# A change to a kernel

A Trainium2 kernel in raw Bass. Each change is traced through the code before it is run; then its result is given, and at the end why.

## The inputs

From the reference program:

~~~python
D_MODEL = 1024
BATCH = 1
SEQ = 256
DEPTH = 2
N_BRANCH = 4
HEAD_DIM = 64
BRANCH_WIDTH = D_MODEL // N_BRANCH
N_HEADS = BRANCH_WIDTH // HEAD_DIM
NORM_EPS = 1e-6
RW_DECAY_LORA = 64
RW_AAA_LORA = 64
RW_GATE_LORA = 128
RW_DECAY_SCALE = 0.606531
RW_LN_EPS = 64e-5
SB_BLOCK = 128
RET_CHUNK = 128
RET_GN_EPS = 1e-5
ROPE_BASE = 10000.0
CONV_WIDTH = 31
CONV_LN_EPS = 1e-5
D_FF = 2816
N_EXPERTS = 8
TOP_K = 2
D_FF_EXPERT = 1408
MOE_BLOCK = 256
RW_IN = 3 * BRANCH_WIDTH + RW_DECAY_LORA + RW_AAA_LORA + RW_GATE_LORA
SB_IN = 3 * BRANCH_WIDTH
RET_IN = 4 * BRANCH_WIDTH
CONV_IN = 2 * BRANCH_WIDTH
N_IN = RW_IN + SB_IN + RET_IN + CONV_IN
MIX_SPLITS = [RW_IN, RW_IN + SB_IN, RW_IN + SB_IN + RET_IN]
RW_SPLITS = [BRANCH_WIDTH, 2 * BRANCH_WIDTH, 3 * BRANCH_WIDTH,
             3 * BRANCH_WIDTH + RW_DECAY_LORA, 3 * BRANCH_WIDTH + RW_DECAY_LORA + RW_AAA_LORA]
DEPTH_2 = 1
N_HEADS_2 = 8
N_KV_GROUPS = 2
GROUP_SIZE = N_HEADS_2 // N_KV_GROUPS
CMP_STRIDE = 16
def setup_inputs(seed=0):
    out = dict(first_inputs(seed))
    for name, value in second_inputs(seed + 1).items():
        if name != "x":
            out[name + "_2"] = value
    return out
def setup_inputs(seed=0):
    import zlib
    import numpy as np
    out = dict(_drawn_inputs(seed))
    spreads = {}
    factors = {'rw_w2': 3.013,
     'rw_k_k': 15.136,
     'rw_ln_b': 8.0,
     'sb_q_norm': 3.072,
     'sb_k_norm': 2.737,
     'conv_b': 7.087,
     'conv_ln_b': 8.0,
     'q_norm_gain_2': 8.0,
     'k_norm_gain_2': 8.0,
     'cmp_b1_2': 8.0,
     'lru_ba_2': 64.0,
     'lru_bx_2': 45.236,
     'rel_bias_2': 5.845}
    for name, (base, spread) in spreads.items():
        noise = np.random.default_rng([zlib.crc32(name.encode()), seed]).standard_normal(out[name].shape)
        drawn = base * np.exp(spread * noise) if base else spread * noise
        out[name] = __import__('jax').numpy.asarray(drawn.astype(out[name].dtype))
    for name, factor in factors.items():
        out[name] = (out[name] * factor).astype(out[name].dtype)
    return out
~~~

## The kernel

This version passes the check below. Parts that the changes do not touch are left out, as marked.

~~~python
import concourse.bass as bass
import numpy as np
from concourse import mybir
F32 = mybir.dt.float32
U32 = mybir.dt.uint32
I32 = mybir.dt.int32
F32R = mybir.dt.float32r
ALU = mybir.AluOpType
ACT = mybir.ActivationFunctionType
AX = mybir.AxisListType
P = 128
T = 256
# ... lines 13 to 16 left out
RING = 11
HIS = 3
HD = 64
CH = 32
NCH = T // CH
# ... lines 22 to 25 left out
TAPS = 31
# ... lines 27 to 45 left out
PCOL = {}
# ... lines 47 to 55 left out
QCOL = {}
# ... lines 57 to 71 left out
EPS_COL = {"norm": 0, "sbq": 1, "rwln": 2, "gn": 3, "one": 4}
# ... lines 73 to 101 left out
    before = (same & (i[:, None] < i[None, :])).astype(np.float32)
    upto = (same & (i[:, None] <= i[None, :])).astype(np.float32)
# ... lines 104 to 106 left out
    put("eps", np.tile(np.array([NORM_EPS, NORM_EPS * HD, RW_LN_EPS, GN_EPS, 1.0, 0, 0, 0], np.float32), (P, 1)))
# ... lines 108 to 119 left out
    def done(self, engine, name=None, by=1):
        self.count[engine] += by
        if name:
            assert (self.section, name) not in self.steps, name
            self.steps[self.section, name] = (engine, self.count[engine])
        return self.sem[engine], by
    def after(self, name, section=None):
        engine, n = self.known[section or self.section, name] if self.known is not None else ("pe", 1)
        return self.sem[engine], n
def program(nc, dram, known):
    plan = Plan(nc, known)
    after, done = plan.after, plan.done
    blk_in = [nc.alloc_semaphore(f"block_in_slot{s}") for s in range(RING)]
    blk_used = nc.alloc_semaphore("blocks_used")
    sb = lambda name, *dims: nc.alloc_sbuf_tensor(name, [P, int(np.prod(dims))], F32)[:, :]
# ... lines 135 to 149 left out
    banks = {n: nc.alloc_psum_tensor(f"bank_{n}", [P, 512], F32)[:, :] for n in ("P0", "P1", "Z0", "Z1", "O", "C", "Y", "X")}
# ... lines 151 to 153 left out
    C = lambda name, i=0, n=None: col(cst, CCOL, name, i, n)
    eps = lambda name: C("eps", EPS_COL[name], 1)
# ... lines 156 to 204 left out
    cut.at = at
# ... lines 206 to 208 left out
    cut.at[0] = start + a * n
# ... lines 210 to 213 left out
    pe.matmul(out, hi, x_hi, start=start, stop=False, skip_group_check=True)
    pe.matmul(out, hi, x_lo, start=False, stop=False, skip_group_check=True)
    return pe.matmul(out, lo, x_hi, start=False, stop=stop, skip_group_check=True)
def load_blocks(env, sp, first, last):
    for n in range(first, last):
        if n >= RING:
            sp.wait_ge(env["blk_used"], n - RING + 1)
        sp.dma_start(env["ring"][:, n % RING, :], env["dram"]["stream"][n]).then_inc(env["blk_in"][n % RING], 16)
class Blocks:
# ... lines 223 to 225 left out
    def next(self):
        slot, r = (self.first + self.n) % RING, (self.first + self.n) // RING
        self.pe.wait_ge(self.env["blk_in"][slot], (r + 1) * 16)
        self.n += 1
        return self.env["ring"][:, slot, :]
    def col(self):
        return self.next().rearrange("p (k n) -> p k n", k=KD)
    def split(self, k=KD):
        slot, part = (self.first + self.n) % RING, self.splits % len(self.slots)
# ... lines 235 to 237 left out
        return (self.slots[part].rearrange("p (k n) -> p k n", k=k),
                self.env["ring_lo"][:, slot, :].rearrange("p (k n) -> p k n", k=k))
# ... lines 240 to 246 left out
class HiParts:
# ... lines 248 to 250 left out
        self.done = env["sem"]("blocks_hi_parts_written", section)
    def upto(self, count):
        env, a = self.env, self.a
        for i in range(self.n, min(count, len(self.blocks))):
            n = self.first + self.blocks[i]
            slot = n % RING
            a.wait_ge(env["blk_in"][slot], (n // RING + 1) * 16)
            if i >= len(self.slots):
                a.wait_ge(env["blk_used"], self.first + self.blocks[i - len(self.slots)] + 1)
            elif self.first:
                a.wait_ge(env["blk_used"], self.first)
            a.activation(self.slots[i % len(self.slots)], env["ring"][:, slot, :], ACT.Copy)\
             .then_inc(self.done, 1)
            self.n = i + 1
class LoParts:
# ... lines 266 to 269 left out
        self.done = env["sem"]("blocks_lo_parts_written", section)
    def upto(self, count):
        env, v = self.env, self.v
        for i in range(self.n, min(count, len(self.blocks))):
            slot = (self.first + self.blocks[i]) % RING
            v.wait_ge(self.hi_done, i + 1)
# ... lines 276 to 282 stand in the diff
    after, done, ident, C = env["after"], env["done"], env["ident"], env["C"]
    cut = carver(env)
    cut.at[0] = SPARE_AT
# ... lines 286 to 308 left out
def mix_section(env, layer):
    nc, dram, x, banks, h_hi, h_lo = (env[n] for n in ("nc", "dram", "x", "banks", "h_hi", "h_lo"))
    after, done, C, eps, ident, col, plan = (env[n] for n in ("after", "done", "C", "eps", "ident", "col", "plan"))
    first = MIX1_AT if layer else 0
    P0, P1, Z0, Z1, BO, BC, BY, BX = (banks[n] for n in ("P0", "P1", "Z0", "Z1", "O", "C", "Y", "X"))
    pair = lambda b: b.rearrange("p (j t) -> p j t", j=2)
    quad = lambda b: b.rearrange("p (j t) -> p j t", j=4)
    cut = carver(env)
    prm = env["params"][:, layer]
    R = lambda name, i=0, n=1: col(prm, PCOL, name, i, n)
# ... lines 319 to 321 left out
    KR = cut(2, NCH, 2, P)
    BK = cut(2, 2, NCH, P)
# ... lines 324 to 327 left out
    MT = cut(2, 4, P)
# ... lines 329 to 331 left out
    yT = MT[:, 0].rearrange("p a n -> p (a n)").rearrange("p (j t) -> p j t", j=2)
    cut.at[0] = region_at
# ... lines 334 to 337 left out
    cut.at[0] = max(cut.at[0], region_end)
# ... lines 339 to 343 left out
    rg, acc, scr = (cut(2, T) for _ in range(3))
# ... lines 345 to 348 left out
    assert cut.at[0] <= SPARE_AT, cut.at[0]
    cut.at[0] = SPARE_AT
    sbqn, sbkn = cut(2, T), cut(2, T)
# ... lines 352 to 358 stand in the diff
    mview = merged.rearrange("p k t -> p (k t)")
    rq, rkk, rqr, rkr = (mview[:, i * 512:(i + 1) * 512].rearrange("p (j t) -> p j t", j=2) for i in range(4))
    sqx = merged
# ... lines 362 to 368 left out
    def gpsimd(g):
# ... lines 370 to 372 left out
        if layer == 0:
            g.memset(KR, 0.0).then_inc(*done("pool"))
        g.memset(BK, 0.0).then_inc(*done("pool"))
        g.memset(u[:, :, 0:PAD], 0.0).then_inc(*done("pool", "zeroed"))
    def tensor(pe):
# ... lines 378 to 389 left out
        def project_values():
            for b in range(4):
                hi, lo = blocks.split(2)
                for i in range(2):
                    k = 2 * b + i
                    for a in range(TT2):
                        s = slice(a * P, (a + 1) * P)
                        mm = three_passes(pe, (P0, P1)[a], h_hi[:, k, s], h_lo[:, k, s], hi[:, i, :], lo[:, i, :],
# ... lines 398 to 403 left out
        for k in range(KD):
# ... lines 405 to 408 left out
            mm = pe.matmul(BX[:, 0:T], C("ones"), sqx[:, k, :], start=(k == 0), stop=(k == KD - 1))
        mm.then_inc(*done("pe", "ssx"))
        bank_of = [P0, P1]
        readers = {}
        def take(bank, reader):
            if bank.tensor.name in readers:
                pe.wait_ge(*after(readers[bank.tensor.name]))
            readers[bank.tensor.name] = reader
# ... lines 417 to 443 left out
        pe.matmul(BX, C("headones"), flat(scr), start=True, stop=True).then_inc(*done("pe", "kk_ss"))
        take(P0, "values_0")
        take(P1, "values_1")
# ... lines 447 to 456 left out
        pe.matmul(BC, C("headones"), flat(scr), start=True, stop=True).then_inc(*done("pe", "rkr_sum"))
# ... lines 458 to 463 left out
        take(BX, "sbq_rms")
        pe.wait_ge(*after("sbq_sq"))
        pe.matmul(BX, C("headones"), flat(sbo), start=True, stop=True).then_inc(*done("pe", "sbq_ss"))
        in_proj("conv_a")
        take(BX, "sbk_rms")
        pe.wait_ge(*after("sbk_sq"))
        pe.matmul(BX, C("headones"), flat(sbo), start=True, stop=True).then_inc(*done("pe", "sbk_ss"))
        in_proj("conv_b")
# ... lines 472 to 486 left out
        def apply(branch, y, ready):
            pe.wait_ge(*after(ready))
            w = [blocks.next(), blocks.next()]
            for q in range(4):
                bank = bank_of[turn[0] % 2]
                turn[0] += 1
                take(bank, f"applied_{branch}_{q}")
                for j in range(2):
                    d = 2 * q + j
                    for c in range(2):
                        mm = pe.matmul(bank[:, j * T:(j + 1) * T], w[c][:, d * P:(d + 1) * P], y[:, c, :],
                                       start=(c == 0), stop=(c == 1))
                        if c == 0:
                            blocks.release(mm)
                mm.then_inc(*done("pe", f"p_{branch}_{q}"))
            blocks.unreleased += 2
        def gram(c):
            z = Z0 if c % 2 == 0 else Z1
# ... lines 505 to 517 stand in the diff
            take(o, f"BK_{c}")
            for w in range(2):
                for j in range(2):
                    mm = pe.transpose(quad(o)[:, 2 * w + j, :], BK[:, w, j, c, :], ident)
# ... lines 522 to 526 left out
        def mt_of(g, k):
            return [G[:, 4 * g + i, 0, :] for i in range(4)] if k == 0 else [MT[:, k % 2, i, :] for i in range(4)]
        def squares(g, k):
# ... lines 530 to 535 left out
            for i in range(4):
                mm = pe.matmul(quad(BC)[:, i, :], mt[i], m[i], start=True, stop=True)
            mm.then_inc(*done("pe", f"p_M_{g}_{k}"))
            if k < 4:
                take(BX, f"MT_{g}_{k}")
                for i in range(4):
                    mm = pe.matmul(quad(BX)[:, i, :], m[i], mt[i], start=True, stop=True)
                mm.then_inc(*done("pe", f"p_MT_{g}_{k}"))
        def inverse(g, k):
# ... lines 545 to 547 left out
            for i in range(4):
                mm = pe.matmul(quad(BY)[:, i, :], M[:, k % 2, i, :], TI[:, 4 * g + i, :], start=True, stop=True)
# ... lines 550 to 585 left out
        take(Z1, "ret_std")
        pe.wait_ge(*after("ret_sq"))
        pe.matmul(Z1, C("headones"), flat(scr), start=True, stop=True).then_inc(*done("pe", "ret_ss"))
# ... lines 589 to 609 stand in the diff
            take(z, f"sb_sp_{hh}")
            pe.matmul(z[:, 0:T], sbk[b:b + HD, j, 0:P], sbq[b:b + HD, j, :], start=True, stop=False,
                      skip_group_check=True)
# ... lines 613 to 623 left out
        def scan_rhs(c):
            take(BC, f"rhs_{c}")
            if c:
                pe.wait_ge(*after(f"S_{c}"))
                for j in range(2):
                    pe.matmul(BC[:, 0:HD], KR[:, j, c, 0, :], S[:, c % 2, j, :], start=(j == 0), stop=False)
# ... lines 630 to 634 left out
        def scan_state(c):
            pe.wait_ge(*after(f"sa_{c}"))
            if c < NCH - 1:
                take(BC, f"S_{c + 1}")
                for j in range(2):
                    o = BC[:, (2 + j) * HD:(3 + j) * HD]
                    pe.matmul(o, BK[:, 0, j, c, :], sa, start=True, stop=False)
                    mm = pe.matmul(o, BK[:, 1, j, c, :], Vst[:, c, :], start=False, stop=True)
                mm.then_inc(*done("pe", f"p_S_{c + 1}"))
            y = BY[:, c * HD:(c + 1) * HD]
            if c:
                for j in range(2):
                    pe.matmul(y, KR[:, j, c, 1, :], S[:, c % 2, j, :], start=(j == 0), stop=False)
# ... lines 648 to 666 left out
        stream = gate_stream()
        def gate_products(count):
            for _ in range(count):
                next(stream)
# ... lines 671 to 675 left out
        for c in range(NCH):
            hh = c // 2
            scan_rhs(c)
# ... lines 679 to 692 stand in the diff
            take(bank, f"yT_{a}")
            pe.wait_ge(*after("yn"))
            for i in range(4):
                mm = pe.transpose(bank[0:HD, i * P:(i + 1) * P], yst[:, 4 * a + i, :], ident)
            mm.then_inc(*done("pe", f"p_yT_{a}"))
        gate_products(16)
        apply("rw", gg, "rw_out")
# ... lines 700 to 718 left out
        for q in range(4):
            pe.wait_ge(*after(f"sqx2_{q}"))
            for j in range(2):
                mm = pe.matmul(Z0[:, 0:T], C("ones"), sqx2[:, 2 * q + j, :], start=(q + j == 0), stop=(q + j == 4))
# ... lines 723 to 725 left out
    def scalar(a):
        def link(ins, name=None):
            ins.then_inc(*done("act", name))
            a.wait_ge(plan.sem["act"], plan.count["act"])
        def act(out, in_, func, name=None, **kw):
            link(a.activation(out, in_, func, **kw), name)
        hi = HiParts(env, a, first, MIX_SPLIT)
        if layer == 0:
            a.wait_ge(env["sem"]("early_constants_in", "load"), 16)
        act(small[:, 16:17], C("ones", 0, 1), ACT.Sqrt)
        for q in range(4):
            a.wait_ge(*(after(f"x_{q}", "dense") if layer else after(f"x_{2 * q + 1}", "load")))
            act(sqx[:, 2 * q:2 * q + 2, :], x[:, 2 * q:2 * q + 2, :], ACT.Square, f"sqx_{q}")
        hi.upto(2)
        a.wait_ge(*after("ssx"))
        act(az[:, 0:T], BX[:, 0:T], ACT.Sqrt, "x_rms", scale=1.0 / D, bias=eps("norm"))
# ... lines 742 to 747 left out
        for q in range(4):
            hi.upto(2 * q + 4)
            a.wait_ge(*after(f"p_rw_raw{q}"))
            act(praw[:, 2 * q:2 * q + 2, 1:T + 1], pair((P0, P1)[q % 2]), ACT.Copy, f"rw_raw{q}")
        hi.upto(10)
        a.wait_ge(*after("kkr"))
        act(scr, kk, ACT.Square, "kk_sq")
        hi.upto(12)
        a.wait_ge(*after("p_sbq_raw"))
        act(sbq, pair(P0), ACT.Copy, "sbq_raw")
        act(sbo, sbq, ACT.Square, "sbq_sq")
        act(pm[0:64, 4, :], pm[0:64, 4, :], ACT.Tanh, "lora_w_in")
        act(pm[:, 5, :], pm[:, 5, :], ACT.Tanh, "lora_g_th", scale=0.5)
        hi.upto(14)
        a.wait_ge(*after("p_sbk_raw"))
        act(sbk, pair(P1), ACT.Copy, "sbk_raw")
        a.wait_ge(*after("w0h"))
        a.wait_ge(*after("lora_w"))
        for j in range(2):
            act(sig[:, j, :], Z0[:, j * T:(j + 1) * T], ACT.Tanh, "thw" if j else None, scale=0.5, bias=w0h[:, j:j + 1])
        a.wait_ge(*after("lora_a"))
        for j in range(2):
            act(av[:, j, :], Z1[:, j * T:(j + 1) * T], ACT.Tanh, "tha" if j else None, scale=0.5,
                bias=w0h[:, 2 + j:3 + j])
        a.wait_ge(*after("kk_ss"))
        act(kn, pair(BX), ACT.Sqrt, "kk_norm")
        hi.upto(15)
        a.wait_ge(*after("cum"))
        act(eP, cumL, ACT.Exp, scale=-RW_SCALE)
        act(eN, cumL, ACT.Exp, scale=RW_SCALE)
        act(eM, prev, ACT.Exp, "decays", scale=-RW_SCALE)
        hi.upto(17)
        for i in range(2):
            a.wait_ge(*after(f"p_values_{i}"))
            act(values[:, :, i, :], pair((P0, P1)[i]), ACT.Copy, f"values_{i}")
        a.wait_ge(*after("lora_g"))
        act(gg, pair(BO), ACT.Copy, "g")
        for i, (name, out, b) in enumerate((("rq_raw", rq, P0), ("rk_raw", rkk, P1), ("rg", rg, P0))):
# ... lines 786 to 788 left out
        act(acc, rg, ACT.Tanh, "rg_th", scale=0.5)
        a.wait_ge(*after("sbq_ss"))
        act(sbqn, pair(BX), ACT.Sqrt, "sbq_rms", bias=eps("sbq"))
        act(sbo, sbk, ACT.Square, "sbk_sq")
        hi.upto(26)
        a.wait_ge(*after("p_conv_a"))
        act(u[:, :, PAD:PAD + T], pair(P1), ACT.Copy, "conv_a")
        a.wait_ge(*after("sbk_ss"))
        act(sbkn, pair(BX), ACT.Sqrt, "sbk_rms", scale=1.0 / HD, bias=eps("norm"))
        hi.upto(28)
        a.wait_ge(*after("p_conv_b"))
# ... lines 800 to 806 stand in the diff
            act(gates[:, slot, d:d + 2, :], pair((P1, P0)[gturn(q) % 2]), ACT.Tanh, f"gate_{q}", scale=0.5)
        gturn = lambda q: q if q < 8 else q + 8
        for c in range(NCH):
            hi.upto(28 + c)
            a.wait_ge(*after(f"p_BK_{c}"))
            act(BK[:, :, :, c, :], quad((BO, BC)[c % 2]).rearrange("p (w j) n -> p w j n", w=2), ACT.Copy, f"BK_{c}")
# ... lines 813 to 815 left out
        def m_copy(g, k):
            a.wait_ge(*after(f"p_M_{g}_{k}"))
            act(M[:, k % 2], quad(BC), ACT.Copy, f"M_{g}_{k}")
# ... lines 819 to 835 left out
        act(scr, rkk, ACT.Square, "ret_sq")
        m_copy(1, 2)
        hi.upto(43)
        a.wait_ge(*after("ret_ss"))
        act(rq, pair(Z1), ACT.Sqrt, "ret_std", scale=1.0 / HD, bias=eps("gn"))
# ... lines 841 to 869 stand in the diff
        a.wait_ge(*after("sb_o_3"))
        act(sbo, pair(BO), ACT.Copy, "sb_out")
        a.wait_ge(*after("y_var"))
        act(small[:, 8:16], small[:, 0:8], ACT.Sqrt, "y_std", scale=1.0 / HD, bias=eps("rwln"))
        hi.upto(58)
# ... lines 875 to 881 left out
        act(small[:, 16:17], C("ones", 0, 1), ACT.Sqrt)
        for q in range(4):
            hi.upto(62 + 2 * q)
            a.wait_ge(*after(f"x_{q}"))
            act(sqx2[:, 2 * q:2 * q + 2, :], x[:, 2 * q:2 * q + 2, :], ACT.Square, f"sqx2_{q}")
# ... lines 887 to 890 left out
        act(az[:, 0:T], Z0[:, 0:T], ACT.Sqrt, "x2_rms", scale=1.0 / D, bias=eps("norm"))
        h_part("h2_hi", "h2")
    def vector(v):
        def link(ins, name=None):
            ins.then_inc(*done("dve", name))
            v.wait_ge(plan.sem["dve"], plan.count["dve"])
        tt = lambda out, a0, a1, op, name=None: link(v.tensor_tensor(out, a0, a1, op), name)
        ts = lambda out, a0, s1, s2, op0, op1=None, name=None: link(
            v.tensor_scalar(out, a0, s1, s2, op0) if op1 is None else v.tensor_scalar(out, a0, s1, s2, op0, op1), name)
        stt = lambda out, a0, s, a1, op0, op1, name=None: link(
            v.scalar_tensor_tensor(out=out, in0=a0, scalar=s, in1=a1, op0=op0, op1=op1), name)
        MUL, ADD, SUB, MAX = ALU.mult, ALU.add, ALU.subtract, ALU.max
        lo = LoParts(env, v, first, MIX_SPLIT)
        def h_part(name, hi_name, q):
            v.wait_ge(*after(f"{hi_name}_{q}"))
            k = slice(2 * q, 2 * q + 2)
            tt(h_lo[:, k, :], merged[:, k, :], h_hi[:, k, :].bitcast(F32), SUB, f"{name}_{q}")
        def normed(gain, name):
            link(v.reciprocal(az[:, 0:T], az[:, 0:T]))
            for k in range(KD):
                stt(merged[:, k, :], x[:, k, :], R(gain, k), az[:, 0:T], MUL, MUL, f"{name}_{k // 2}" if k % 2 else None)
# ... lines 912 to 918 left out
        ts(w0h, R("w0", 0, 4), 0.5, None, MUL, name="w0h")
        v.wait_ge(*after("praw_zeroed"))
        for q in range(4):
            lo.upto(2 * q + 4)
            v.wait_ge(*after(f"rw_raw{q}"))
            tt(scr, praw[:, 2 * q:2 * q + 2, 0:T], praw[:, 2 * q:2 * q + 2, 1:T + 1], SUB)
            for j in range(2):
                out = vv[:, j, :] if q == 2 else pm[:, 2 * q + j - (2 if q == 3 else 0), :]
                stt(out, scr[:, j, :], R("mu", 2 * q + j), praw[:, 2 * q + j, 1:T + 1], MUL, ADD,
                    "v" if q == 2 and j else None)
        for j in range(2):
            ts(kk[:, j, :], pm[:, 2 + j, :], R("k_k", j), None, MUL, name="kkr" if j else None)
# ... lines 931 to 959 left out
        for hh in range(4):
            lo.upto(18 + hh)
            j, b, c0 = hh // 2, (hh % 2) * HD, hh * CH
            tt(KR[b:b + HD, j, :, 0, c0:c0 + CH], chunks(kk, j, b), chunks(eM, j, b), MUL)
            tt(KR[b:b + HD, j, :, 1, c0:c0 + CH], chunks(pm, j, b), chunks(eP, j, b), MUL)
            tt(BK[b:b + HD, 0, j, :, c0:c0 + CH], chunks(kk, j, b), chunks(av, j, b), MUL)
            tt(BK[b:b + HD, 1, j, :, c0:c0 + CH], chunks(kp, j, b), chunks(eN, j, b), MUL,
# ... lines 967 to 978 left out
        ts(acc, acc, 0.5, 0.5, MUL, ADD)
        tt(rg, rg, acc, MUL, "rg_silu")
        def sb_norm(name, i):
            rms, raw = (sbqn, sbq) if name == "sbq" else (sbkn, sbk)
            if i == 0:
                v.wait_ge(*after(f"{name}_rms"))
            if i < 2:
                link(v.reciprocal(rms[:, i, :], rms[:, i, :]))
            else:
                stt(raw, raw, R("sb_q" if name == "sbq" else "sb_k"), rms, MUL, MUL, f"{name}_n")
        lo.upto(26)
        cos, sin = (C(n).unsqueeze(1).broadcast_to([P, 2, T]) for n in ("cos", "sin"))
        for raw, out, bank, swap, name in ((rq, rqr, BO, "swap_q", "rot_q"), (rkk, rkr, BC, "swap_k", "rot_k")):
            tt(out, raw, cos, MUL)
            v.wait_ge(*after(swap))
            tt(scr, pair(bank), sin, MUL, name)
            tt(out, out, scr, ADD, name + "_in")
        lo.upto(28)
        v.wait_ge(*after("conv_b"))
        stt(u[:, :, PAD:PAD + T], acc, 1.0, u[:, :, PAD:PAD + T], ADD, MUL)
        def taps(first, last):
            for k in range(first, last):
                for j in range(2):
                    w = R("dw", j * TAPS + k)
                    if k == 0:
                        ts(acc[:, j, :], u[:, j, 0:T], w, None, MUL)
                    else:
                        stt(acc[:, j, :], u[:, j, k:k + T], w, acc[:, j, :], MUL, ADD)
        for c in range(NCH):
            lo.upto(28 + c)
            v.wait_ge(*after(f"p_gram_{c}"))
            tt(G[:, c], quad((Z0, Z1)[c % 2]), C("grams").rearrange("p (a n) -> p a n", a=4), MUL, f"gram_{c}")
            if c % 4 == 3:
                g = c // 4
                v.wait_ge(*after(f"p_A_{g}"))
# ... lines 1014 to 1020 stand in the diff
        def mt_copy(g, k):
            v.wait_ge(*after(f"p_MT_{g}_{k}"))
            link(v.tensor_copy(MT[:, k % 2], quad(BX)), f"MT_{g}_{k}")
        def inverse_add(g, k):
            v.wait_ge(*after(f"p_TI_{g}_{k}"))
            t = TI[:, 4 * g:4 * g + 4, :]
            tt(t, t, quad(BY), ADD, f"TI_{g}_{k}")
# ... lines 1028 to 1035 left out
        def apply(branch, slot, banks2, pairs=range(4)):
            for q in pairs:
                v.wait_ge(*after(f"p_{branch}_{q}"))
                bank = pair(banks2[q % 2])
                last = branch == "rw"
                gt = gates[:, slot, 2 * q:2 * q + 2, :]
                out = merged[:, 2 * q:2 * q + 2, :]
                if branch == "ret":
                    stt(out, gt, 1.0, bank, ADD, MUL, f"applied_{branch}_{q}")
                else:
                    stt(scr, gt, 1.0, bank, ADD, MUL, f"applied_{branch}_{q}")
                    tt(out, out, scr, ADD, f"merged_{q}" if last else None)
                    if last and q:
                        h_part("m_lo", "m_hi", q - 1)
            if last:
                h_part("m_lo", "m_hi", 3)
# ... lines 1052 to 1057 left out
        for k in range(1, 5):
            inverse_add(0, k)
            lo.upto(37 + k)
            if k < 3:
                mt_copy(0, k + 1)
# ... lines 1063 to 1071 stand in the diff
        stt(rkk, pair(Z0), -1.0 / HD, rq, MUL, ADD, "ret_xc")
        inverse_add(1, 1)
        mt_copy(1, 2)
# ... lines 1075 to 1077 left out
        link(v.reciprocal(rq, rq))
        for j in range(2):
            stt(rkk[:, j, :], rkk[:, j, :], R("ret_gn", j), rq[:, j, :], MUL, MUL)
        tt(rg, rg, rkk, MUL, "ret_out")
        inverse_add(1, 2)
# ... lines 1083 to 1106 stand in the diff
            ts(rhsn, BC[:, 0:HD], -1.0, None, MUL, name=f"rhs_{c}")
            if c and c < NCH - 1:
                for j in range(2):
                    ts(Se[:, j, :], S[:, c % 2, j, :], dec[:, j, c:c + 1], None, MUL)
# ... lines 1111 to 1117 stand in the diff
                v.wait_ge(*after(f"sb_ln_{hh}"))
# ... lines 1119 to 1125 stand in the diff
                    o = BC[:, (2 + j) * HD:(3 + j) * HD]
                    d = dec[:, j, c:c + 1]
                    if c == 0:
# ... lines 1129 to 1134 stand in the diff
        link(v.tensor_reduce(small[:, 0:8], yst, AX.X, ADD))
        ts(small[:, 0:8], small[:, 0:8], 1.0 / HD, None, MUL)
        tt(yst, yst, small[:, 0:8].unsqueeze(2).broadcast_to([P, NCH, HD]), SUB)
        tt(ysq, yst, yst, MUL)
        link(v.tensor_reduce(small[:, 0:8], ysq, AX.X, ADD), "y_var")
        lo.upto(58)
# ... lines 1141 to 1147 stand in the diff
                src = (Z0, Z1)[a][0:HD, :].rearrange("p (c n) -> p c n", c=4)[:, :, hh * CH:(hh + 1) * CH]
                dst = yT[(hh % 2) * HD:(hh % 2 + 1) * HD, hh // 2, a * P:(a + 1) * P].rearrange("p (c t) -> p c t", c=4)
                link(v.tensor_copy(dst, src), f"yT_{a}" if hh == 3 else None)
        for j in range(2):
            ts(yT[:, j, :], yT[:, j, :], R("rw_ln_w", j), R("rw_ln_b", j), MUL, ADD)
# ... lines 1153 to 1159 stand in the diff
        for q in range(4):
            lo.upto(62 + 2 * q)
            v.wait_ge(*after(f"p_x_{q}"))
            xs = x[:, 2 * q:2 * q + 2, :]
            stt(xs, pair((P1, P0)[q % 2]), 0.5, xs, MUL, ADD, f"x_{q}")
# ... lines 1165 to 1181 left out
def gathered_sections(env):
    x, wt, parts, banks, rg, rt = (env[n] for n in ("x", "wt", "parts", "banks", "router_gain", "token_rms"))
    after, done, C, eps, ident, col, plan = (env[n] for n in ("after", "done", "C", "eps", "ident", "col", "plan"))
    P0, P1, Z0, Z1, BO, BC, BY, BX = (banks[n] for n in ("P0", "P1", "Z0", "Z1", "O", "C", "Y", "X"))
    QUAD = 4
    wide = lambda g: 256 if g < GROUPS - 1 else 128
    group_banks = (P0, P1)
    x_banks = (BO, BC, Z0, Z1)
    gain = lambda k: col(env["params"][:, 1], PCOL, "norm_ffn", k, 1)
    cut = carver(env)
# ... lines 1192 to 1211 left out
    cut.at[0] = PARAMS2_AT
# ... lines 1213 to 1215 left out
    tm_bank = lambda a, half: (BO, BC, BY, BX)[2 * a + half]
    gather_banks = (P0, P1, Z0, Z1, BO, BC, BY, BX)
# ... lines 1218 to 1234 left out
    def routing_tensor(pe):
# ... lines 1236 to 1267 left out
        pe.matmul(Z0[:, 16:24], C("ones"), chosen[:, 1, :], start=False, stop=True).then_inc(*done("pe", "ranks"))
        pe.wait_ge(*after("parts"))
    def routing_scalar(a):
# ... lines 1271 to 1277 left out
        a.activation(rt, ss[:, 0, :], ACT.Sqrt, scale=1.0 / D, bias=eps("norm")).then_inc(*done("act", "token_root"))
# ... lines 1279 to 1284 left out
        for i in range(2):
            a.activation(vec[0:8, i, 0:VEC], (P0, P1)[i][0:8, 0:VEC], ACT.Copy).then_inc(*done("act", "vec" if i else None))
# ... lines 1287 to 1289 left out
    def routing_vector(v):
        def link(ins, name=None):
            ins.then_inc(*done("dve", name))
            v.wait_ge(plan.sem["dve"], plan.count["dve"])
        tt = lambda out, a0, a1, op, name=None: link(v.tensor_tensor(out, a0, a1, op), name)
        ts = lambda out, a0, s1, s2, op0, op1=None, name=None: link(
            v.tensor_scalar(out, a0, s1, s2, op0) if op1 is None else v.tensor_scalar(out, a0, s1, s2, op0, op1), name)
        stt = lambda out, a0, s, a1, op0, op1, name=None: link(
            v.scalar_tensor_tensor(out=out, in0=a0, scalar=s, in1=a1, op0=op0, op1=op1), name)
        MUL, ADD, SUB, MAX = ALU.mult, ALU.add, ALU.subtract, ALU.max
# ... lines 1300 to 1438 left out
        hi = HiParts(env, a, MOE_AT, range(EXPERTS * EXP_BLOCKS), slots=slots)
# ... lines 1440 to 1468 left out
    def vector(v):
        def link(ins, name=None):
            ins.then_inc(*done("dve", name))
            v.wait_ge(plan.sem["dve"], plan.count["dve"])
        tt = lambda out, a0, a1, op, name=None: link(v.tensor_tensor(out, a0, a1, op), name)
        ts = lambda out, a0, s1, s2, op0, op1=None, name=None: link(
            v.tensor_scalar(out, a0, s1, s2, op0) if op1 is None else v.tensor_scalar(out, a0, s1, s2, op0, op1), name)
        stt = lambda out, a0, s, a1, op0, op1, name=None: link(
            v.scalar_tensor_tensor(out=out, in0=a0, scalar=s, in1=a1, op0=op0, op1=op1), name)
        MUL, ADD, SUB, MAX = ALU.mult, ALU.add, ALU.subtract, ALU.max
        lo = LoParts(env, v, MOE_AT, range(EXPERTS * EXP_BLOCKS), slots=slots)
# ... lines 1480 to 1522 left out
    after, done, ident, plan = (env[n] for n in ("after", "done", "ident", "plan"))
# ... lines 1524 to 1526 left out
    cut = carver(env)
    cut.at[0] = SPARE_AT
# ... lines 1529 to 1570 left out
        hi = env["dense_hi_parts"]
# ... lines 1572 to 1578 left out
        lo = env["dense_lo_parts"]
# ... lines 1580 to 1597 left out
def overflow_section(env):
# ... lines 1599 to 1602 left out
    up_banks, Z0, Z1 = (banks["P0"], banks["P1"]), banks["Z0"], banks["Z1"]
# ... lines 1604 to 1608 left out
    cut = carver(env)
    h = cut(KD, T)
    cut.at[0] = env["overflow_at"]
# ... lines 1612 to 1615 left out
    def sync(sp):
        with sp.Fori(0, EXPERTS) as e:
            for n in range(EXP_BLOCKS):
# ... lines 1619 to 1621 left out
                sp.dma_start(w[:, n % SLOTS, :], env["dram"]["stream"][block]).then_inc(block_in[n % SLOTS], 16)
# ... lines 1623 to 1660 left out
    def scalar(a):
        with a.Fori(0, EXPERTS) as e:
            for g in range(GROUPS):
                a.wait_ge(groups_in, a.snap(e * GROUPS + (g + 1)))
                for t in range(TT2):
                    a.activation(sl[:, t, 0:wide(g)], up_banks[t][:, 0:wide(g)], ACT.Silu, scale=rt[:, t:t + 1]).then_inc(gated, 1)
# ... lines 1667 to 1689 left out
def second_section(env):
    nc, dram, x, banks, h_hi, h_lo = (env[n] for n in ("nc", "dram", "x", "banks", "h_hi", "h_lo"))
    after, done, C, eps, ident, col, plan = (env[n] for n in ("after", "done", "C", "eps", "ident", "col", "plan"))
    P0, P1, Z0, Z1, BO, BC, BY, BX = (banks[n] for n in ("P0", "P1", "Z0", "Z1", "O", "C", "Y", "X"))
    pair = lambda b: b.rearrange("p (j t) -> p j t", j=2)
    cut = carver(env)
    cut.at[0] = PARAMS2_AT
    prm = cut(QN)
    cut.at[0] = 0
    R = lambda name, i=0, n=1: col(prm, QCOL, name, i, n)
# ... lines 1700 to 1711 left out
    cut.at[0] = -(-cut.at[0] // 8) * 8
# ... lines 1713 to 1726 left out
    gn = cut(4, T)
# ... lines 1728 to 1739 left out
    cut.at[0] = tabs_at
# ... lines 1741 to 1766 left out
        def take(bank, reader):
            if bank.tensor.name in readers:
                pe.wait_ge(*after(readers[bank.tensor.name]))
            readers[bank.tensor.name] = reader
# ... lines 1771 to 1987 left out
        def link(ins, name=None):
            ins.then_inc(*done("act", name))
            a.wait_ge(plan.sem["act"], plan.count["act"])
        def act(out, in_, func, name=None, **kw):
            link(a.activation(out, in_, func, **kw), name)
        hi = env["second_hi_parts"]
# ... lines 1994 to 2066 left out
        for n, out, bias, lru_banks in (("r", ru, "ba", (Z0, Z1)), ("i", iu, "bx", (BC, BO))):
# ... lines 2068 to 2106 left out
    def vector(v):
        def link(ins, name=None):
            ins.then_inc(*done("dve", name))
            v.wait_ge(plan.sem["dve"], plan.count["dve"])
        tt = lambda out, a0, a1, op, name=None: link(v.tensor_tensor(out, a0, a1, op), name)
        ts = lambda out, a0, s1, s2, op0, op1=None, name=None: link(
            v.tensor_scalar(out, a0, s1, s2, op0) if op1 is None else v.tensor_scalar(out, a0, s1, s2, op0, op1), name)
        stt = lambda out, a0, s, a1, op0, op1, name=None: link(
            v.scalar_tensor_tensor(out=out, in0=a0, scalar=s, in1=a1, op0=op0, op1=op1), name)
        MUL, ADD, SUB, MAX = ALU.mult, ALU.add, ALU.subtract, ALU.max
        lo = env["second_lo_parts"]
# ... lines 2118 to 2164 left out
        y, z, z2, acc = (sp8[:, 4 * i:4 * i + 4] for i in range(1, 5))
# ... lines 2166 to 2241 left out
        for n in range(16):
# ... lines 2243 to 2247 left out
            if 1 <= n <= 8 and n % 2:
# ... lines 2249 to 2251 left out
                link(v.reciprocal(rec, rec))
                stt(ru[:, j, :], ru[:, j, :], 1.0, rec, ADD, MUL)
                stt(tmp[:, j, :], tmp[:, j, :], 2.0, rec, MUL, MUL)
# ... lines 2255 to 2261 left out
        for i in range(2):
            v.wait_ge(*after("p_o_15" if i else "p_o_7"))
            tt(o[:, 2 * i:2 * i + 2, :], gn[:, 2 * i:2 * i + 2, :], pair((BO, BX)[i]), MUL, f"o_{i}")
        for name, gate in (("yb", mg), ("ya", mga)):
            for i in range(4):
                v.wait_ge(*after(f"p_{name}_{i}"))
                bank = pair((P1, P0)[i % 2])
                g2 = gate[:, 2 * i:2 * i + 2, :]
                out = sqx[:, 2 * i:2 * i + 2, :]
                if name == "yb":
                    stt(out, g2, 1.0, bank, ADD, MUL, f"yb_{i}")
                else:
                    stt(tmp[:, 0:2, :], g2, 1.0, bank, ADD, MUL, f"ya_{i}")
# ... lines 2275 to 2278 left out
        for i in range(4):
# ... lines 2280 to 2282 left out
            stt(xs, pair((P1, P0)[i % 2]), 0.5, xs, MUL, ADD, f"x_{i}")
# ... lines 2284 to 2288 left out
def _colblocks(w):
    n = w.shape[1] // P
    return w.reshape(KD, P, n, P).transpose(2, 1, 0, 3).reshape(n, P, D)
# ... lines 2292 to 2294 left out
def _rowblocks(w):
    return w.reshape(-1, P, D)
def _chans(a, n):
    return a.reshape(n, P).T
def lay_out(i):
    stream = []
    def expert(w1, w3, w2):
        a, b, c = _colblocks(w1), _colblocks(w3), _rowblocks(w2)
        for f in range(len(c)):
            stream.extend([a[f:f + 1], b[f:f + 1]])
            if f:
                stream.append(c[f - 1:f])
        stream.append(c[len(c) - 1:])
    for l in range(LAYERS):
        win = _colblocks(i["w_in"][l])
# ... lines 2310 to 2316 stand in the diff
        else:
            for e in range(EXPERTS):
                w1, w3, c = i["moe_w1"][0][e], i["moe_w3"][0][e], _rowblocks(i["moe_w2"][0][e])
                for kind, n in expert_order():
                    cols = slice(256 * n, min(256 * n + 256, FF_TILES * P))
                    stream.append(c[n:n + 1] if kind == "down" else
# ... lines 2323 to 2325 left out
    qb = _colblocks(w[:, 0:512][:, heads])
    kv = _colblocks(w[:, 512:1280])
    gnb = _colblocks(w[:, 1280:1792][:, heads])
    ub, glb = _colblocks(w[:, 1816:2328]), _colblocks(w[:, 2328:2840])
    ga, gb = _colblocks(w[:, 2840:3864]), _colblocks(w[:, 3864:4888])
    cw = i["cmp_w1_2"].reshape(2, 4, 4, P, 256).transpose(0, 1, 3, 2, 4).reshape(2, 4, P, D)
    vb = _wideblocks(np.concatenate([w[:, 896:1024], w[:, 1152:1280]], 1))
    br = _colblocks(np.concatenate([w[:, 1792:1816], np.zeros((D, P - 24), np.float32)], 1))
    stream += [kv[0:2], qb, kv[2:3], kv[4:5], vb, br, cw[0], gnb[0:2], cw[1], gnb[2:4], ub, glb, gb, ga,
               _rowblocks(i["w_proj_b_2"]), _rowblocks(i["w_proj_a_2"][heads]), _colblocks(i["w_out_2"])]
    stream = np.concatenate(stream, 0)
    prm = np.zeros((LAYERS, P, PN), np.float32)
    for l in range(LAYERS):
# ... lines 2339 to 2344 left out
        for name, key in (("w0", "rw_w0"), ("a0", "rw_a0"), ("k_k", "rw_k_k"), ("k_a", "rw_k_a"), ("r_k", "rw_r_k"),
                          ("rw_ln_w", "rw_ln_w"), ("rw_ln_b", "rw_ln_b"), ("ret_gn", "ret_gn"), ("conv_b", "conv_b"),
                          ("conv_ln_w", "conv_ln_w"), ("conv_ln_b", "conv_ln_b")):
# ... lines 2348 to 2350 left out
        put("dw", i["conv_dw"][l].reshape(TAPS, 2, P).transpose(2, 1, 0).reshape(P, 2 * TAPS))
# ... lines 2352 to 2366 left out
    for name, key in (("conv_b", "conv_b_2"), ("ba", "lru_ba_2"), ("bx", "lru_bx_2"), ("lambda", "lru_lambda_2")):
# ... lines 2368 to 2390 left out
def kernel(**inputs):
# ... lines 2392 to 2394 left out
    stream, prm, p2 = lay_out(i)
# ... lines 2396 to 2405 left out
~~~

## The check

Each version is built for the chip and then run in the instruction-level simulator with its race detector on. The run must end, and the outputs must be finite and agree with the reference within bounds. A version can fail by a data race, a semaphore race, a deadlock, NaN or inf, wrong values, a read of memory that it has not written, or a refusal by the build. The simulator fills memory that was never written with NaN and refuses most reads of bytes that still belong to an earlier tile.

## Change 1, to the kernel above

~~~diff
--- before.py
+++ after.py
@@ -276,7 +276,10 @@
             v.tensor_tensor(env["ring_lo"][:, slot, :], env["ring"][:, slot, :], self.slots[i % len(self.slots)].bitcast(F32),
                             ALU.subtract).then_inc(self.done, 1)
             self.n = i + 1
-MIX_SPLIT = [n for n in range(74) if n not in (42, 43, 44, 45, 60, 61, 64, 65)]
+GRAM_EXTRA = 3
+SCAN_STEPS = [7, 7, 7, 6, 7, 6, 6, 6]
+scan_steps = lambda c: 6 * c + sum(SCAN_STEPS[:c])
+MIX_SPLIT = [n for n in range(74) if n not in (42, 43, 52, 53, 60, 61, 64, 65)]
 SEC_SPLIT = [*range(11), 15, 16, 21, 22, *range(23, 47), *range(55, 63)]
 def load_section(env):
     nc, dram, x, ring, banks = env["nc"], env["dram"], env["x"], env["ring"], env["banks"]
@@ -352,7 +355,8 @@
     uflat, rflat = u.rearrange("p j t -> p (j t)"), rv.rearrange("p a t -> p (a t)")
     A1 = sbo.rearrange("p j t -> p (j t)").rearrange("p (i n) -> p i n", i=4)
     exz = vv.rearrange("p j t -> p (j t)")[:, 0:384]
-    at_ = uflat[:, 0:384]
+    at_ = sbqn.rearrange("p j t -> p (j t)")[:, 0:384]
+    conv_std = MT[:, 1].rearrange("p a n -> p (a n)")[:, 0:T]
     S = rflat[:, 0:256].rearrange("p (a j n) -> p a j n", a=2, j=2)
     Se = rflat[:, 256:384].rearrange("p (j n) -> p j n", j=2)
     rhsn, sa = rflat[:, 384:448], rflat[:, 448:512]
@@ -505,13 +509,14 @@
             take(z, f"gram_{c}")
             for w in range(2):
                 for j in range(2):
-                    mm = pe.matmul(z[:, w * T:(w + 1) * T], BK[:, w, j, c, :],
-                                   KR[:, j, c].rearrange("p w n -> p (w n)"), start=(j == 0), stop=(j == 1))
+                    own = slice(j * HD, (j + 1) * HD)
+                    mm = pe.matmul(quad(z)[:, 2 * w:2 * w + 2, own], BK[:, w, j, c, :], KR[:, j, c, :, own], start=True, stop=True)
             mm.then_inc(*done("pe", f"p_gram_{c}"))
             if c % 4 == 0:
                 take(BX, f"A_{c // 4}")
             for j in range(2):
-                mm = pe.matmul(quad(BX)[:, c % 4, :], KR[:, j, c, 0, :], BK[:, 0, j, c, :], start=(j == 0), stop=(j == 1))
+                own = slice(j * HD, (j + 1) * HD)
+                mm = pe.matmul(quad(BX)[:, c % 4, own], KR[:, j, c, 0, :], BK[:, 0, j, c, own], start=True, stop=True)
             if c % 4 == 3:
                 mm.then_inc(*done("pe", f"p_A_{c // 4}"))
             o = BO if c % 2 == 0 else BC
@@ -589,21 +594,22 @@
         inverse(1, 2)
         squares(1, 3)
         gate(15)
-        take(Z0, "conv_xc")
-        pe.wait_ge(*after("conv_y"))
-        for j in range(2):
-            mm = pe.matmul(Z0[:, 0:T], C("ones"), acc[:, j, :], start=(j == 0), stop=(j == 1))
-        mm.then_inc(*done("pe", "conv_sum"))
         inverse(1, 3)
         squares(1, 4)
-        take(Z1, "conv_std")
-        pe.wait_ge(*after("conv_sq"))
-        for j in range(2):
-            mm = pe.matmul(Z1[:, 0:T], C("ones"), scr[:, j, :], start=(j == 0), stop=(j == 1))
-        mm.then_inc(*done("pe", "conv_ss"))
         inverse(1, 4)
         apply("ret", rg, "ret_out")
-        apply("conv", acc, "conv_out")
+        def conv_sum():
+            take(BX, "conv_xc")
+            pe.wait_ge(*after("conv_y"))
+            for j in range(2):
+                mm = pe.matmul(BX[:, 0:T], C("ones"), acc[:, j, :], start=(j == 0), stop=(j == 1))
+            mm.then_inc(*done("pe", "conv_sum"))
+        def conv_squares():
+            take(BX, "conv_std")
+            pe.wait_ge(*after("conv_sq"))
+            for j in range(2):
+                mm = pe.matmul(BX[:, T:2 * T], C("ones"), scr[:, j, :], start=(j == 0), stop=(j == 1))
+            mm.then_inc(*done("pe", "conv_ss"))
         def sb_z(hh):
             z = Z0 if hh % 2 == 0 else Z1
             b, j = (hh % 2) * HD, hh // 2
@@ -679,14 +685,20 @@
             if c % 2 == 0:
                 sb_z(hh)
             gate_products(6)
+            if c == 2:
+                conv_sum()
+            if c == 3:
+                conv_squares()
             scan_sa(c)
             if c % 2 == 1:
                 sb_cum(hh)
-            gate_products(6)
+            gate_products(SCAN_STEPS[c])
             scan_state(c)
             if c % 2 == 1:
                 attend(hh, sbv, at_, f"sb_a_{hh}", f"sb_o_{hh}")
-        gate_products(16)
+            if c == 4:
+                apply("conv", acc, "conv_out")
+        gate_products(12)
         apply("sb", sbo, "sb_out")
         for a in range(2):
             bank = (Z0, Z1)[a]
@@ -800,7 +812,7 @@
         a.wait_ge(*after("rg_silu"))
         act(acc, pair(P0), ACT.Tanh, "conv_b", scale=0.5)
         def gate(q):
-            slot, d = (q // 4) % 2, 2 * (q % 4)
+            slot, d = (0, 1, 1, 0)[q // 4], 2 * (q % 4)
             a.wait_ge(*after(f"p_gate_{q}"))
             if q >= 8:
                 a.wait_ge(*after(f"applied_{('conv', 'ret')[slot]}_3"))
@@ -841,29 +853,32 @@
         m_copy(1, 3)
         hi.upto(44)
         gate(7)
-        a.wait_ge(*after("conv_xc"))
-        act(scr, acc, ACT.Square, "conv_sq")
         m_copy(1, 4)
-        a.wait_ge(*after("conv_ss"))
-        act(at_[:, 0:T], Z1[:, 0:T], ACT.Sqrt, "conv_std", scale=1.0 / T, bias=eps("gn"))
-        a.wait_ge(*after("conv_lin"))
-        act(scr, acc, ACT.Tanh, "conv_th", scale=0.5)
         for c in range(NCH):
             hh = c // 2
             if c % 2 == 0:
-                hi.upto(44 + 12 * c // 8)
+                hi.upto(44 + scan_steps(c) // 8)
                 a.wait_ge(*after(f"sb_z_{hh}"))
                 act(exz, (Z0, Z1)[hh % 2][:, 0:384], ACT.Abs)
                 act(exz, exz, ACT.Exp, scale=-1.0)
                 act(exz, exz, ACT.Ln, f"sb_ln_{hh}", bias=eps("one"))
             if c % 2 == 1:
-                hi.upto(44 + (12 * c + 6) // 8)
+                hi.upto(44 + (scan_steps(c) + 6) // 8)
                 a.wait_ge(*after(f"sb_cum_{hh}"))
                 if hh:
                     a.wait_ge(*after(f"sb_o_{hh - 1}"))
                 act(at_, (Z0, Z1)[hh % 2][:, 0:384], ACT.Exp, f"sb_a_{hh}")
-            if c not in (0, 4):
-                q = 8 + (c - 1 if c < 4 else c - 2)
+            if c == 2:
+                a.wait_ge(*after("conv_xc"))
+                act(scr, acc, ACT.Square, "conv_sq")
+            if c == 3:
+                a.wait_ge(*after("conv_ss"))
+                act(conv_std, BX[:, T:2 * T], ACT.Sqrt, "conv_std", scale=1.0 / T, bias=eps("gn"))
+            if c == 4:
+                a.wait_ge(*after("conv_lin"))
+                act(scr, acc, ACT.Tanh, "conv_th", scale=0.5)
+            if c not in (0, 5):
+                q = 8 + (c - 1 if c < 5 else c - 2)
                 hi.upto(44 + 2 * (q - 7))
                 gate(q)
         hi.upto(56)
@@ -1014,7 +1029,7 @@
                 A = M[:, 0] if g == 0 else A1
                 tt(A, quad(BX), C("negstrict").unsqueeze(1).broadcast_to([P, 4, P]), MUL, f"A_{g}")
             lo.upto(29 + c)
-            taps(3 * c, 3 * c + 3)
+            taps(2 * c + min(c, GRAM_EXTRA), 2 * c + 2 + min(c + 1, GRAM_EXTRA))
         def inverse_start(g):
             tt(TI[:, 4 * g:4 * g + 4, :], G[:, 4 * g:4 * g + 4, 0, :], ident.unsqueeze(1).broadcast_to([P, 4, P]), ADD,
                f"TI_{g}_0")
@@ -1063,9 +1078,7 @@
             if k < 4:
                 ret_s(k)
                 sb_norm("sbq", k - 1)
-            taps(22 + 2 * k, min(24 + 2 * k, TAPS))
-        for j in range(2):
-            ts(acc[:, j, :], acc[:, j, :], 0.5, R("conv_b", j), MUL, ADD, name="conv_y" if j else None)
+            taps(14 + GRAM_EXTRA + 2 * k, 16 + GRAM_EXTRA + 2 * k)
         mt_copy(1, 1)
         lo.upto(42)
         v.wait_ge(*after("ret_sum"))
@@ -1083,24 +1096,12 @@
         mt_copy(1, 3)
         sb_norm("sbk", 1)
         lo.upto(44)
-        v.wait_ge(*after("conv_sum"))
-        for j in range(2):
-            stt(acc[:, j, :], Z0[:, 0:T], -1.0 / T, acc[:, j, :], MUL, ADD, "conv_xc" if j else None)
         inverse_add(1, 3)
-        v.wait_ge(*after("conv_std"))
-        link(v.reciprocal(at_[:, 0:T], at_[:, 0:T]))
-        for j in range(2):
-            stt(acc[:, j, :], acc[:, j, :], R("conv_ln_w", j), at_[:, 0:T], MUL, MUL)
-        for j in range(2):
-            ts(acc[:, j, :], acc[:, j, :], R("conv_ln_b", j), None, ADD, name="conv_lin" if j else None)
         inverse_add(1, 4)
         apply("ret", 1, (P1, P0), range(2))
         sb_norm("sbk", 2)
-        v.wait_ge(*after("conv_th"))
-        ts(scr, scr, 0.5, 0.5, MUL, ADD)
-        tt(acc, acc, scr, MUL, "conv_out")
         apply("ret", 1, (P1, P0), range(2, 4))
-        apply("conv", 0, (P1, P0))
+        scan_taps = 24 + GRAM_EXTRA
         for c in range(NCH):
             hh = c // 2
             v.wait_ge(*after(f"p_rhs_{c}"))
@@ -1111,7 +1112,16 @@
             if c % 2 == 0:
                 z = (Z0, Z1)[hh % 2][:, 0:384]
                 v.wait_ge(*after(f"sb_z_{hh}"))
-            lo.upto(44 + (12 * c + 6) // 8)
+            lo.upto(44 + (scan_steps(c) + 6) // 8)
+            if c < 2:
+                taps(scan_taps + 2 * c, min(scan_taps + 2 * c + 1, TAPS))
+            if c == 2:
+                for j in range(2):
+                    ts(acc[:, j, :], acc[:, j, :], 0.5, R("conv_b", j), MUL, ADD, name="conv_y" if j else None)
+            if c == 4:
+                v.wait_ge(*after("conv_th"))
+                ts(scr, scr, 0.5, 0.5, MUL, ADD)
+                tt(acc, acc, scr, MUL, "conv_out")
             v.wait_ge(*after(f"p_sa_{c}"))
             link(v.tensor_copy(sa, BC[:, HD:2 * HD]), f"sa_{c}")
             if c % 2 == 0:
@@ -1119,7 +1129,20 @@
                 stt(az, z, 0.0, exz, MAX, ADD, f"sb_sp_{hh}_raw")
                 for o in (0, T):
                     tt(az[:, o:o + P], az[:, o:o + P], C("strictT"), MUL, f"sb_sp_{hh}" if o else None)
-            lo.upto(44 + (12 * c + 12) // 8)
+            lo.upto(44 + scan_steps(c + 1) // 8)
+            if c < 2:
+                taps(min(scan_taps + 2 * c + 1, TAPS), min(scan_taps + 2 * c + 2, TAPS))
+            if c == 2:
+                v.wait_ge(*after("conv_sum"))
+                for j in range(2):
+                    stt(acc[:, j, :], BX[:, 0:T], -1.0 / T, acc[:, j, :], MUL, ADD, "conv_xc" if j else None)
+            if c == 3:
+                v.wait_ge(*after("conv_std"))
+                link(v.reciprocal(conv_std, conv_std))
+                for j in range(2):
+                    stt(acc[:, j, :], acc[:, j, :], R("conv_ln_w", j), conv_std, MUL, MUL)
+                for j in range(2):
+                    ts(acc[:, j, :], acc[:, j, :], R("conv_ln_b", j), None, ADD, name="conv_lin" if j else None)
             if c < NCH - 1:
                 v.wait_ge(*after(f"p_S_{c + 1}"))
                 for j in range(2):
@@ -1129,6 +1152,8 @@
                         ts(S[:, 1, j, :], o, d, None, MUL, name="S_1" if j else None)
                     else:
                         stt(S[:, (c + 1) % 2, j, :], o, d, Se[:, j, :], MUL, ADD, f"S_{c + 1}" if j else None)
+            if c == 4:
+                apply("conv", 0, (P1, P0))
         lo.upto(56)
         v.wait_ge(*after("p_y_7"))
         link(v.tensor_copy(yst, BY.rearrange("p (c v) -> p c v", c=NCH)), "y")
@@ -1141,7 +1166,7 @@
         v.wait_ge(*after("y_std"))
         link(v.reciprocal(small[:, 8:16], small[:, 8:16]))
         tt(yst, yst, small[:, 8:16].unsqueeze(2).broadcast_to([P, NCH, HD]), MUL, "yn")
-        apply("sb", 0, (P0, P1))
+        apply("sb", 1, (P0, P1))
         for a in range(2):
             v.wait_ge(*after(f"p_yT_{a}"))
             for hh in range(4):
@@ -1153,7 +1178,7 @@
         tt(yT, yT, bonus, ADD)
         tt(gg, gg, yT, MUL, "rw_out")
         lo.upto(60)
-        apply("rw", 1, (P1, P0))
+        apply("rw", 0, (P1, P0))
         if layer:
             tt(env["router_gain"], R("router", 0, 64).rearrange("p (k e) -> p k e", k=KD),
                R("norm_ffn", 0, 8).unsqueeze(2).broadcast_to([P, KD, EXPERTS]), MUL, "router_gain")
@@ -2310,7 +2335,7 @@
         wide = _wideblocks(np.concatenate([i["w_in"][l][:, 1536:1792], i["w_in"][l][:, 2304:2560]], 1))
         stream += [win[0:12], wide, win[14:18], win[20:26]]
         g, b = i["w_gate"][l], i["w_branch"][l]
-        stream += [_colblocks(g[3]), _colblocks(g[2]), _rowblocks(b[2]), _rowblocks(b[3]), _colblocks(g[1]),
+        stream += [_colblocks(g[3]), _colblocks(g[2]), _rowblocks(b[2]), _colblocks(g[1]), _rowblocks(b[3]),
                    _colblocks(g[0])[:6], _rowblocks(b[1]), _colblocks(g[0])[6:], _rowblocks(b[0]), _colblocks(i["w_out"][l])]
         if l == 0:
             expert(i["ffn_w1"][0], i["ffn_w3"][0], i["ffn_w2"][0])
~~~

### Trace

1. The hunks, in order.
- Constants: `SCAN_STEPS`, `scan_steps`, `GRAM_EXTRA`; unsplit blocks 44, 45 become 52, 53.
- `at_` moves from `u` to `sbqn`; new `conv_std` in `MT[:, 1]`.
- Gram and A matmuls (banks Z0/Z1, BX) use only 64 columns per j.
- PE: conv sums move to BX, into the scan at c=2 and c=3; conv apply goes after c=4; gate product counts change.
- ScalarE: gate slots (0,1,1,0); conv activations inside the scan; new `hi.upto` counts; skipped gate trip 4 becomes 5.
- VectorE: taps redistributed, conv steps inside the scan, new `lo.upto` counts; sb and rw gate slots swapped.
- Host stream: `b[3]` moves behind `g[1]`.

2. Stream positions. The first part takes 12+4+4+6 = 26 blocks. Then g3 is 26..33, g2 34..41, b2 42,43, g1 44..51, b3 52,53, g0[:6] 54..59, b1 60,61, g0[6:] 62,63, b0 64,65, w_out 66..73. The new `MIX_SPLIT` excludes exactly the row blocks 42, 43, 52, 53, 60, 61, 64, 65. Split index 42 is block 44, index 49 is block 51, index 50 is block 54. This closes.

3. Gate products. `sum(SCAN_STEPS)` = 52, and 8*6 = 48, plus 12 gives 112, as 96+16 did before. 14 blocks with 8 steps each give 112. After c=4, `scan_steps(5)` = 30+34 = 64 steps, which is 8 blocks: g1 is exactly consumed when `apply("conv", ...)` takes 52 and 53. The generator's body is left out. Bank parity: gates 8..11 now follow 4 apply turns rather than 8, both even, so `gturn` still names the right bank.

4. Gate slots. q 8..11 go to slot 1 and wait for `applied_ret_3`; q 12..15 go to slot 0 and wait for `applied_conv_3`. VectorE applies sb with slot 1 and rw with slot 0. The trips c=1,2,3,4 run q=8..11, and c=6,7 run 12 and 13. q=12 comes after the conv apply at c=4. No cycle there.

5. Gram. Head hh writes columns 32*hh of `KR` and `BK` with j = hh//2, so j=0 fills columns 0..63 and j=1 fills 64..127. The rest of `KR` and `BK` is zero from the memsets. The dropped half of each old two-term sum was therefore zero. Both matmuls now have `start=True`; the Trainium skill's PSUM page says the second clears the bank's bits and not its data, and nothing accumulates later onto the first's columns. The values hold.

6. Taps. Gram trips: c=0 runs (0,3), c=1 (3,6), c=2 (6,9), c=3 (9,11), c=7 (17,19). Then k=1 runs (19,21) and k=4 (25,27). With `scan_taps` = 27, c=0 runs 27 and 28, c=1 runs 29 and 30. All 31 taps run once, in order, before `conv_y` at c=2. `at_` no longer overlies `u`, so the late reads of `u` are not spoiled by `sb_a_0`. `sbqn`'s last use as rms is `sb_norm("sbq", 2)`, before the scan on VectorE; `sb_a_0` follows `sb_cum_0`, which needs VectorE's `sb_sp_0`.

7. `conv_std` in `MT[:, 1]`: the last odd-k copy is `mt_copy(1, 3)`. PE's inverse work precedes its conv sums in program order, and ScalarE writes `conv_std` only after `conv_ss`. This closes.

8. Split parts against the new waits. ScalarE makes hi part i and increments `blocks_hi_parts_written`; VectorE's `lo.upto(count)` does `v.wait_ge(self.hi_done, i + 1)` for each i below count. Does every lo count have a hi count that can be reached first?
- c=0, s=0: ScalarE `hi.upto(44)`. VectorE `lo.upto(44 + 6//8)` = 44, later `lo.upto(44 + 13//8)` = 45. ScalarE reaches 45 at c=1 after only `sb_z_0`. Fine.
- c=1, s=13: ScalarE `hi.upto(44 + 19//8)` = 46, then `sb_cum_0`, then q=8 with `hi.upto(46)` and gate 8 (16 steps; PE has run 19 by the middle of c=1). VectorE: `lo.upto(46)`, then at the end `lo.upto(44 + 26//8)` = 47. ScalarE gets to c=2 and `hi.upto(47)` without needing VectorE's end of c=1. Fine.

9. c=2, s = 12+14 = 26. ScalarE in order: `hi.upto(44 + scan_steps(c) // 8)` = 44+3 = 47; `sb_z_1`; three activations; then `if c == 2: a.wait_ge(*after("conv_xc"))`; and only after `conv_sq`, q = 9 with `hi.upto(44 + 2 * (q - 7))` = 48. So its hi count stands at 47 while it waits for `conv_xc`.
VectorE in order at c=2: rhs_2, `sb_z_1`, then `lo.upto(44 + (scan_steps(c) + 6) // 8)` = 44 + 32//8 = 48. This enters i=47 and waits for `hi_done` >= 48. After it come `conv_y`, `sa_2`, the second `lo.upto(44 + 39//8)` = 48, the wait for `conv_sum`, and last the `stt` named `conv_xc`.

10. Can anything else raise the hi count to 48? `gate` holds no `hi.upto`, and the c=1 trip asked for 46 only. The ScalarE scan loop stands whole in the diff, and before it the count is 44. No other engine makes hi parts. So ScalarE waits for `conv_xc` from VectorE, and VectorE waits for hi part 48 from ScalarE. PE sits at `conv_sum`, waiting for `conv_y`, behind the same lo wait. Both queues are strict FIFO, by the Trainium skill's TensorE page, so neither passes its wait.
Before the change, the same place was `lo.upto(44 + 30//8)` = 47 and `hi.upto(44 + 24//8)` = 47, with no `conv_xc` wait in the scan. The step count of 32 combined with the placed `conv_xc` wait closes the cycle.

11. Remaining places. At c=3 (s=39) the lo counts are 49 and 50. ScalarE there waits for `conv_ss`, whose inputs are `conv_sq` and PE's steps, while hi stands at 48 until its odd-trip `hi.upto(44 + 45//8)` = 49, made first. At c=4 (s=51) hi is 50 and `lo.upto(51)` precedes only `conv_out`; ScalarE waits for `conv_lin` from c=3, whose lo count of 50 ScalarE meets by `hi.upto(50)`. No second cycle shows there. `BX` is shared by both conv sums, and `take(BX, "conv_std")` waits for `conv_xc` before the second write.

12. Weighing. Buffers, stream, banks and values hold in the places traced. The cycle of steps 9 and 10 depends on no timing and is met in layer 0 at scan trip 2, before any output. The forecast is a deadlock: VectorE at `lo.upto(48)`, ScalarE at `conv_xc`.

Verdict before the run: it deadlocks (chance of passing: 3 in 100).

### Result

The version deadlocked.

~~~text
DeadlockException: Deadlock detected!
simulate(): machine quiescent with 33 timeline(s) still parked — deadlock:
  core 0 I-174: parked on SemWait { wait: SyncWait { sync_type: semaphore, id: 116, ant_name: Some("blocks_used"), wait_mode: sem_ge_imm, wait_value: Some(48), wait_reg: None }, receive_overhead_ns: 0 }
  core 0 I-2082: parked on SemWait { wait: SyncWait { sync_type: semaphore, id: 102, ant_name: Some("dve_steps"), wait_mode: sem_ge_imm, wait_value: Some(223), wait_reg: None }, receive_overhead_ns: 29 }
  core 0 I-523: parked on SemWait { wait: SyncWait { sync_type: semaphore, id: 102, ant_name: Some("dve_steps"), wait_mode: sem_ge_imm, wait_value: Some(335), wait_reg: None }, receive_overhead_ns: 35 }
[cut]
~~~

## Trying a fix

Steps 9 and 10 found this cycle. `blocks_used` 48 is the loader before block 58, since 58 - 11 + 1 = 48: a follower. The `dve_steps` waits, 223 and 335, name no engine; the message is cut. Hi part 48 must precede ScalarE's `conv_xc` wait.

~~~diff
--- before.py
+++ after.py
@@ -870,4 +870,5 @@
                 act(at_, (Z0, Z1)[hh % 2][:, 0:384], ACT.Exp, f"sb_a_{hh}")
             if c == 2:
+                hi.upto(44 + (scan_steps(c) + 6) // 8)
                 a.wait_ge(*after("conv_xc"))
                 act(scr, acc, ACT.Square, "conv_sq")
~~~

The added call asks for 44 + 32 // 8 = 48, so VectorE passes its lo wait and reaches `conv_xc`. With three hi slots, likely, part 48 needs block 46 released, which gate step 24 gives; PE has run 26 by then. Trips 3 to 7, recounted, show every hi count reachable. The left-out release code and a fault hidden so far, such as a race in the moved convolution, remain the risk. Chance of passing: 82 in 100.

The patched version passed the check.

The pass confirms the cure: with part 48 made before the `conv_xc` wait, the cycle is open, and no second fault shows in the simulator; the patched version was not run on a chip. The forecast's slot and release counts rest on left-out lines. The first message even speaks against "gate step 24": the loader parked at 48 means that block 47 was not yet released, and if PE stood at `conv_sum` it had run all 32 steps up to the end of that block. A release then comes later than the block's last step, so block 46 more likely needed a step after 24, which the pass shows was reached. Given up: `conv_sq` now stands behind part 48. Raising the even trips' first hi count to `44 + (scan_steps(c) + 6) // 8` should, by the same counts, serve too; it was not run.

## Why change 1 failed

The deciding rule comes from the code: `v.wait_ge(self.hi_done, i + 1)` has no producer other than ScalarE's own hi parts. The Trainium skill states that ScalarE and VectorE queues are strict FIFO, so a chip would hang too.

Before the change the second lo count of that trip, `44 + 36 // 8` = 48, was met by q=9, with no conv wait ahead of it.

The trace in hindsight. Steps 9 and 10 decided it, and their numbers recount correctly.

One false remark, in step 11: "`lo.upto(51)` precedes only `conv_out`". In trip 4 it also precedes `sa_4`, `S_5` and the conv apply. The step's conclusion survives, because `conv_lin` is written in trip 3.

The patched version adds one line and keeps the rest of the change. Its pass therefore settles, under the simulator, the doubts of steps 2 to 7 on stream order, taps, gram columns and the `conv_std` space. PE's position in step 10 is likely; the message does not name it. Step 3's bank parity rested partly on the left-out generator. The trace named no second fault.

To carry over. When work with cross-engine waits is moved into a loop where one engine feeds parts to another by counts, recompute for each trip the count produced before the new wait and the count the other engine demands before it signals.
